# A change to a kernel

A Trainium2 kernel in raw Bass. Each change is traced through the code before it is run; then its result is given, and at the end why.

## The inputs

From the reference program:

~~~python
D_MODEL = 2048
BATCH = 1
SEQ = 256
DEPTH = 2
DIFF_HEADS = 6
DIFF_HD = 64
DIFF_VD = 2 * DIFF_HD
GLA_HEADS = 4
GLA_DK = 64
GLA_DV = 128
GLA_GATE_RANK = 16
GLA_TAU = 16.0
GLA_CHUNK = 64
MLA_HEADS = 6
MLA_Q_RANK = 512
MLA_KV_RANK = 256
MLA_NOPE = 128
MLA_ROPE = 64
MLA_VD = 128
ROPE_THETA = 10000.0
D_FF = 5632
Q_BLOCK = 128
EPS = 1e-6
IN_SPLIT_SIZES = (
    DIFF_HEADS * 2 * DIFF_HD,
    DIFF_HEADS * 2 * DIFF_HD,
    DIFF_HEADS * DIFF_VD,
    GLA_HEADS * GLA_DK,
    GLA_HEADS * GLA_DK,
    GLA_HEADS * GLA_DV,
    GLA_GATE_RANK,
    GLA_HEADS * GLA_DV,
    MLA_Q_RANK,
    MLA_KV_RANK,
    MLA_ROPE,
)
IN_COLS = sum(IN_SPLIT_SIZES)
MIX_WIDTH = DIFF_HEADS * DIFF_VD + GLA_HEADS * GLA_DV + MLA_HEADS * MLA_VD
kernel_name = "hybrid_diffattn_gla_mla_parallel_heads"
_drawn_inputs = setup_inputs
def setup_inputs(seed: int = 0) -> dict:
    key = jax.random.key(seed)
    ks = jax.random.split(key, 24)
    f32 = jnp.float32
    def w(k, shape, fan_in):
        return jax.random.normal(k, shape, f32) * (fan_in ** -0.5)
    def gain(k, shape):
        return 1.0 + 0.02 * jax.random.normal(k, shape, f32)
    return {
        "x": jax.random.normal(ks[0], (BATCH, SEQ, D_MODEL), f32),
        "positions": jnp.broadcast_to(jnp.arange(SEQ, dtype=jnp.int32), (BATCH, SEQ)),
        "attn_norm": gain(ks[1], (DEPTH, D_MODEL)),
        "w_in": w(ks[2], (DEPTH, D_MODEL, IN_COLS), D_MODEL),
        "diff_lambda_q1": 0.1 * jax.random.normal(ks[3], (DEPTH, DIFF_HD), f32),
        "diff_lambda_k1": 0.1 * jax.random.normal(ks[4], (DEPTH, DIFF_HD), f32),
        "diff_lambda_q2": 0.1 * jax.random.normal(ks[5], (DEPTH, DIFF_HD), f32),
        "diff_lambda_k2": 0.1 * jax.random.normal(ks[6], (DEPTH, DIFF_HD), f32),
        "diff_subln": gain(ks[7], (DEPTH, DIFF_VD)),
        "gla_gate_w": w(ks[8], (DEPTH, GLA_GATE_RANK, GLA_HEADS * GLA_DK), GLA_GATE_RANK),
        "gla_gate_b": 0.01 * jax.random.normal(ks[9], (DEPTH, GLA_HEADS * GLA_DK), f32),
        "gla_norm": gain(ks[10], (DEPTH, GLA_DV)),
        "mla_q_norm": gain(ks[11], (DEPTH, MLA_Q_RANK)),
        "mla_w_q_b": w(ks[12], (DEPTH, MLA_Q_RANK, MLA_HEADS * (MLA_NOPE + MLA_ROPE)), MLA_Q_RANK),
        "mla_kv_norm": gain(ks[13], (DEPTH, MLA_KV_RANK)),
        "mla_w_kv_b": w(ks[14], (DEPTH, MLA_KV_RANK, MLA_HEADS * (MLA_NOPE + MLA_VD)), MLA_KV_RANK),
        "w_out": w(ks[15], (DEPTH, MIX_WIDTH, D_MODEL), MIX_WIDTH),
        "ffn_norm": gain(ks[16], (DEPTH, D_MODEL)),
        "w_gate": w(ks[17], (DEPTH, D_MODEL, D_FF), D_MODEL),
        "w_up": w(ks[18], (DEPTH, D_MODEL, D_FF), D_MODEL),
        "w_down": w(ks[19], (DEPTH, D_FF, D_MODEL), D_FF),
        "final_norm": gain(ks[20], (D_MODEL,)),
    }
def setup_inputs(seed=0):
    import zlib
    import numpy as np
    out = dict(_drawn_inputs(seed))
    spreads = {}
    factors = {'diff_subln': 4.107,
     'gla_gate_b': 8.0,
     'gla_norm': 6.468,
     'mla_q_norm': 8.0,
     'mla_kv_norm': 8.0,
     'ffn_norm': 2.921,
     'final_norm': 2.873}
    for name, (base, spread) in spreads.items():
        noise = np.random.default_rng([zlib.crc32(name.encode()), seed]).standard_normal(out[name].shape)
        drawn = base * np.exp(spread * noise) if base else spread * noise
        out[name] = __import__('jax').numpy.asarray(drawn.astype(out[name].dtype))
    for name, factor in factors.items():
        out[name] = (out[name] * factor).astype(out[name].dtype)
    return out
~~~

## The kernel

This version passes the check below. Parts that the changes do not touch are left out, as marked.

~~~python
from contextlib import ExitStack
import numpy as np
import concourse.bass as bass
from concourse import mybir
F32 = mybir.dt.float32
F32R = mybir.dt.float32r
U8 = mybir.dt.uint8
I32 = mybir.dt.int32
ALU = mybir.AluOpType
ACT = mybir.ActivationFunctionType
AX = mybir.AxisListType
P = 128
D_MODEL, SEQ, DEPTH = 2048, 256, 2
# ... lines 14 to 17 left out
NT = SEQ // P
KT = D_MODEL // P
FT = D_FF // P
NCH = 512
FF_CHUNKS = D_FF // NCH
LEAD = 3
# ... lines 24 to 42 left out
U_OUT = U_LATE + 4 * len(LATE)
U_FF = U_OUT + 4 * (D_MODEL // NCH)
BODY = 8 + D_MODEL // NCH
U_SECOND = U_FF + 8
U_BODY = U_SECOND + BODY
FIRST_SET = 1
LOOP_FROM = 2
U_PEEL = U_BODY + BODY * (FF_CHUNKS - 1 - LOOP_FROM)
U_LAST = U_PEEL + BODY
UNITS = U_LAST + D_MODEL // NCH
ADDS = NT * (D_MODEL // NCH)
X_ADDS = ADDS * (1 + FF_CHUNKS)
QUADS = UNITS // 4
R_MLA = len(EARLY) // 2
R_LATE = R_MLA + MLA_PAIRS
R_OUT = R_LATE + len(LATE) // 2
R_FF = R_OUT + 2
OUT_KT = [[6, 7, 8, 9], [10, 11, 12, 13], [14, 15, 0, 1], [2, 3, 4, 5]]
LEVELS = [64, 32, 16, 8, 4, 2, 1, 0]
# ... lines 62 to 70 left out
SCORE_BANK = [4, 5, 5, 6, 6, 6]
# ... lines 72 to 75 left out
def mix_bank(kt):
    k = [first for _, first in MIX_AT].index(kt)
    return (5 if k % 2 == 0 else 4) if k < len(MIX_EARLY) else 6 + k % 2
def hooks():
    at = {}
# ... lines 81 to 110 left out
    for n, kt in MIX_AT:
# ... lines 112 to 125 left out
    for steps in at.values():
        steps.sort(key=lambda step: order.index(step[0]) if step[0] in order else 0)
    return at
HOOKS = hooks()
# ... lines 130 to 136 left out
def norm_bank(layer, which, r):
    return (6, 7, 6, 7, 6, 7, 4, 5)[r] if layer and which == "norm1" else 4 + r % 4
def bank_rounds():
    used = {b: 0 for b in (4, 5, 6, 7)}
# ... lines 141 to 146 left out
    for layer in range(DEPTH):
# ... lines 148 to 156 left out
ROUND = bank_rounds()
# ... lines 158 to 178 left out
assert A_END <= ARENA
K_ID, K_INV, K_LAM, K_END = 0, P, P + MLA_ROPE // 2, P + MLA_ROPE // 2 + 2 * DEPTH
# ... lines 181 to 194 stand in the diff
LAST_BANK = [{(t, c): ((5, 7), (4, 6), (0, 1), (2, 3))[c][t:t + 1] + ((4, 4, 6, 8)[c],) for c in range(4) for t in range(NT)},
             {(t, c): ((5, 7, 4, 6), (0, 1, 2, 3))[t][c:c + 1] + ((4, 6, 8)[t * (1 + c // 2)],) for c in range(4) for t in range(NT)}]
TWO_PI = [int(2 * np.pi * 2 ** n) / 2 ** n - int(2 * np.pi * 2 ** (n - 7)) / 2 ** (n - 7) for n in (4, 11, 18, 25, 32)]
ROUNDER = 12582912.0
def program(nc, x, positions, w_in, w_q_b, w_kv_b, w_out, w_gate, w_up, w_down, gate_w, gains, rows,
            final_norm, consts, levels, causal, out):
    with ExitStack() as ctx:
        def sem(name):
            return ctx.enter_context(nc.semaphore(name))
# ... lines 204 to 212 left out
        def arena(name, shape, dt, word):
            return place(name, shape, dt, arena_at + 4 * word)
# ... lines 215 to 243 left out
        e = [arena(f"e{i}", [P, 3 * P], F32, at) for i, at in enumerate((A_E1, A_E2, A_ATT, A_ATT + 3 * P))]
        pt = [arena(f"pt{i}", [P, 3 * P], F32, at) for i, at in enumerate((A_PT, A_KL, A_KL + 3 * P))]
# ... lines 246 to 259 stand in the diff
        xt_hi = place("xt_hi", [P, KT, SEQ], F32R, xt_at)
        xt_lo = place("xt_lo", [P, KT, SEQ], F32R, xt_at + 4 * KT * SEQ)
# ... lines 262 to 273 left out
        resid = sb("resid", [P, NT, D_MODEL], F32)
        stage = [place(f"stage{i}", [P, 4 * NCH], F32, stage_at + 16 * NCH * i) for i in range(4)]
        w_lo = [place(f"w_lo{i}", [P, 4 * NCH], F32R, stage_at + 16 * NCH * i) for i in range(4)]
        w_hi = [sb(f"w_hi{i}", [P, 4 * NCH], F32R) for i in range(4)]
# ... lines 278 to 295 left out
        bank = [ctx.enter_context(nc.psum_tensor(f"bank{i}", [P, NCH], F32)) for i in range(8)]
        full = [sem(f"full{s}") for s in range(4)]
# ... lines 298 to 302 left out
        lo_made = [sem(f"lo_made{s}") for s in range(4)]
        used = [sem(f"used{s}") for s in range(4)]
# ... lines 305 to 307 left out
        bank_free = {b: sem(f"bank_free{b}") for b in (4, 5, 6, 7)}
# ... lines 309 to 312 left out
        x_added = sem("x_added")
# ... lines 314 to 320 left out
        gate_neg, gate_ln, gate_silu = sem("gate_neg"), sem("gate_ln"), sem("gate_silu")
        span_made, decay_made, level_made = sem("span_made"), sem("decay_made"), sem("level_made")
        gla_mixed, diff_mixed = sem("gla_mixed"), sem("diff_mixed")
        masked, exped, probs_made = sem("masked"), sem("exped"), sem("probs_made")
        sums_inverted = sem("sums_inverted")
        lam_dot, lam_exp = sem("lam_dot"), sem("lam_exp")
        silu_made, act_made = sem("silu_made"), sem("act_made")
        turned, ft_hi_made, ft_lo_made = sem("turned"), sem("ft_hi_made"), sem("ft_lo_made")
        xs_raw, xs_hi_made, xs_made = sem("xs_raw"), sem("xs_hi_made"), sem("xs_made")
# ... lines 330 to 335 stand in the diff
        def e_of(j):
            return (e[j % 2],) if j < MLA_HEADS else e[2 * (j % 2):2 * (j % 2) + 2]
        def mixed(kt):
            if kt - kt % 2 in MIX_EARLY:
                return mix_hi, mix_lo, kt - MIX_EARLY[0]
            return xt_hi, xt_lo, kt
# ... lines 342 to 347 left out
        def projected(t, col, n):
            return pd[:, t, col:col + n] if col < C_GQ else p2c(t, col, n)
# ... lines 350 to 362 stand in the diff
            if n < U_MLA:
                c, kts = EARLY_UNITS[n]
                return len(kts), EARLY[c][1]
# ... lines 366 to 372 left out
        def _(sp):
            def load_x(c):
                part = slice(c * NCH, (c + 1) * NCH)
# ... lines 376 to 384 left out
            def load(quad, n, sources, second_first=False):
                s = n % 4
                kts, cols = unit_shape(n)
                view = stage[s][:, 0:kts * cols].rearrange("p (k n) -> p k n", k=kts)
                sp.wait_ge(used[s], quad + 1)
                parts = []
                for src in sources:
                    at, m = sum(n_rows for _, n_rows, _ in parts), src.shape[0] // P
                    parts.append((at, m, src))
                for at, m, src in reversed(parts) if second_first else parts:
                    sp.dma_start(view[:, at:at + m, :], src.rearrange("(k p) n -> p k n", p=P)).then_inc(full[s], 16)
# ... lines 396 to 399 left out
            for layer in range(DEPTH):
                def quad(n):
                    return layer * QUADS + n // 4
                for n, (c, kts) in enumerate(EARLY_UNITS):
# ... lines 404 to 412 left out
                    if n == 7:
                        sp.wait_ge(squared, layer * 16 + 8)
                        sp.dma_start(row_sb[:, :], rows[layer].to_broadcast([P, W_END])).then_inc(rows_in, 16)
                        sp.dma_start(gw_sb[:, :], gate_w[layer]).then_inc(rows_in, 16)
                for h in range(MLA_PAIRS):
                    n = U_MLA + 2 * h
                    for k, (w, tiles) in enumerate(((w_q_b, 4), (w_kv_b, 2))):
                        cols = unit_shape(n + k)[1]
                        load(quad(n + k), n + k, halves_of(w, layer, range(tiles), cols * h, cols))
                for n in range(U_LATE, U_OUT):
# ... lines 423 to 434 stand in the diff
                        load(quad(n0 + i) + turn, n0 + i,
                             halves_of(w, layer, range(4 * (i % 4), 4 * (i % 4) + 4), f * NCH, NCH))
# ... lines 437 to 441 left out
                def load_sets(n0, turn, f):
                    for i in range(8):
# ... lines 444 to 446 left out
                        view = stage[s][:, :].rearrange("p (b n) -> p b n", b=4)
# ... lines 448 to 482 left out
        def _(pe):
# ... lines 484 to 487 left out
            for layer in range(DEPTH):
                def need(s, per_layer, k):
                    pe.wait_ge(s, layer * per_layer + k)
# ... lines 491 to 493 left out
                def copied(key, b):
                    pe.wait_ge(bank_free[b], ROUND[layer, key][b] + 2)
# ... lines 496 to 501 left out
                def unit(n, kts, parity, operand, first, last, turn=0, norm=None, midway=()):
# ... lines 503 to 509 left out
                    for i, kt in enumerate(kts):
# ... lines 511 to 532 left out
                        for t in range(NT):
# ... lines 534 to 538 left out
                            mm = pe.matmul(acc, b, wh[:, i, :], start=False, stop=last and i == len(kts) - 1)
                    mm.then_inc(used[s], 1)
                def normed(kt):
                    return xt_hi, xt_lo, kt
                def acc_taken(parity, r):
                    if r == 0:
                        if layer:
                            need(x_added, X_ADDS, NT * (3 + parity))
                        return
                    if r <= R_OUT:
# ... lines 549 to 555 stand in the diff
                        if at == 0 and which == "norm1":
                            pe.wait_ge(x_in[r // 2], 16)
                        else:
                            pe.wait_ge(x_added, at * X_ADDS + NT * (r // 2 + 1) + (ADDS if which == "norm2" else 0))
                        b = norm_bank(at, which, r)
                        pe.wait_ge(bank_free[b], ROUND[at, (which, r)][b] + 1)
                        ps = bank[b]
                        for i in range(2):
                            for t in range(NT):
                                kt = 2 * r + i
                                mm = transpose(ps[:, i * SEQ + t * P:i * SEQ + (t + 1) * P],
# ... lines 567 to 748 left out
                def hook(n):
                    for name, arg in HOOKS.get(n, []):
                        if name in steps:
                            steps[name](arg)
# ... lines 753 to 762 left out
                for h in range(MLA_PAIRS):
                    for kv in range(2):
                        mla_unit(h, kv)
                        hook(U_MLA + 2 * h + kv)
                for c in range(len(LATE)):
                    acc_taken(c % 2, R_LATE + c // 2)
                    for u in range(4):
# ... lines 770 to 785 stand in the diff
                    for half, b in enumerate(banks):
                        for i in range(2):
                            for t in range(NT):
                                j = 2 * half + i
                                mm = transpose(bank[b][:, i * SEQ + t * P:i * SEQ + (t + 1) * P],
                                               act_sb[:, t, j * P:(j + 1) * P])
                        mm.then_inc(turned, 1)
                def hidden_in(f):
                    pe.wait_ge(ft_lo_made, layer * (2 * FF_CHUNKS) + 2 * f + 2)
                def added(f, n):
                    pe.wait_ge(x_added, layer * X_ADDS + 2 * ADDS + f * ADDS + n)
                def gate_up(f, n0):
                    for half in range(2):
                        if n0 == U_FF:
                            acc_taken(half, R_FF)
                        else:
                            pe.wait_ge((silu_made, act_made)[half], layer * (FF_CHUNKS * NT) + NT * f)
                        for u in range(4):
                            unit(n0 + 4 * half + u, range(4 * u, 4 * u + 4), half, normed, u == 0, u == 3,
                                 norm="norm2" if n0 == U_FF and half == 0 else None)
                            if n0 == U_FF and half == 0 and u == 0:
# ... lines 807 to 818 stand in the diff
                    s = n % 4
                    pe.wait_ge(lo_made[s], made(layer * QUADS + n // 4, n) + turn)
                    raw = [(blocks(w_hi[s])[:, b, :], blocks(w_lo[s])[:, b, :]) for b in range(4)]
# ... lines 822 to 828 stand in the diff
                    product(7, mixed_x[0], summed[1], first or own, last)
                    product(5, mixed_x[2], summed[0], first or own, last)
                    if first:
# ... lines 832 to 938 left out
        def _(act):
            count = [0]
            def link(ins):
                count[0] += 1
                ins.then_inc(act_chain, 1)
                return count[0]
# ... lines 945 to 948 left out
            def round_unit(quad, n):
                s = n % 4
                kts, cols = unit_shape(n)
                act.wait_ge(full[s], made(quad, n) * 32)
                act.activation(w_hi[s][:, 0:kts * cols], stage[s][:, 0:kts * cols], ACT.Copy).then_inc(hi_made[s], 1)
# ... lines 954 to 958 left out
            for layer in range(DEPTH):
                count[0] = 0
                def need(s, per_layer, k):
                    act.wait_ge(s, layer * per_layer + k)
# ... lines 963 to 965 left out
                def complete(n):
                    need(used[n % 4], QUADS, n // 4 + 2)
# ... lines 968 to 974 left out
                def squares_of(c, done):
                    for t in range(NT):
                        square(t, c, done + NT * c + t + 1, done + NT * c + t)
                def norm_hi(which, rounds, at):
                    g0 = G_ATTN if which == "norm1" else G_FFN
                    for r in rounds:
                        b = norm_bank(at, which, r)
                        act.wait_ge(bank_full[b], ROUND[at, (which, r)][b] + 1)
                        for i in range(2):
                            kt = 2 * r + i
                            act.activation(xt_hi[:, kt, :], bank[b][:, i * SEQ:(i + 1) * SEQ], ACT.Copy,
                                           scale=gain_sb[:, at, g0 + kt:g0 + kt + 1]).then_inc(xt_hi_made, 1)
# ... lines 987 to 1012 left out
                def norm2():
                    for r in range(KT // 2):
                        if r in (KT // 4, KT // 4 + 2):
                            n = U_FF + (r - KT // 4) // 2 + 1
                            round_unit(layer * QUADS + n // 4, n)
                        norm_hi("norm2", [r], layer)
                    squares_of(3, ADDS)
# ... lines 1020 to 1086 left out
                def head_exp(j):
# ... lines 1088 to 1092 left out
                    for branch in range(1 if j < MLA_HEADS else 2):
                        for t in range(NT):
                            k = 4 * (j % 2) + 2 * branch + t
                            part = e_of(j)[branch][:, t * P:t * P + (t + 1) * P]
                            last = act.activation(part, part, ACT.Exp, bias=nmx[:, k:k + 1], scale=scale,
                                                  accum_out=esum[:, k:k + 1])
                    last.then_inc(exped, 1)
                def head_turn(j):
                    ps = bank_in(("head_turn", j), 4)
                    act.activation(pt[PT_OF[j]][:, :], ps[:, 0:3 * P], ACT.Copy).then_inc(bank_free[4], 1)
                def mix_turn(kt0):
                    ps = bank_in(("mix_turn", kt0), mix_bank(kt0))
                    hi, _, at = mixed(kt0)
                    act.activation(hi[:, at:at + 2, :].rearrange("p a b -> p (a b)"), ps[:, :], ACT.Copy)\
                       .then_inc(xt_hi_made, 2)
                steps = {"evac": evac, "angles": angles_made, "qa_rms": qa_rms, "qa_turn": qa_turn,
                         "mla_q": mla_q, "mla_kv": mla_kv,
# ... lines 1110 to 1135 stand in the diff
                        round_unit(quad, n)
                        if between:
                            between()
                        return
                    s = n % 4
                    act.wait_ge(full[s], made(quad, n) * 32)
                    act.activation(w_hi[s][:, 0:3 * NCH], stage[s][:, 0:3 * NCH], ACT.Copy).then_inc(raw_hi_made, 1)
                    if between:
                        between()
# ... lines 1145 to 1150 stand in the diff
                        if i == 1 and n0 != U_FF:
                            ff_turn(f - 1, TURN_BANKS, 0)
                        if i == 3:
                            if n0 == U_FF:
                                need(rstd_made, len(POW), POW["norm2"] + 1)
                            act.wait_ge(used[3], layer * QUADS + (n0 + 3) // 4 + 2)
                            for t in range(NT):
# ... lines 1158 to 1164 stand in the diff
                        if i == SETS[-1] + 1:
                            act.wait_ge(used[SETS[-1] % 4], layer * QUADS + (n0 + SETS[-1]) // 4 + 2 + turn)
                            act.activation(kept[0][:, :], bank[4][:, :], ACT.Copy).then_inc(first_kept, 1)
# ... lines 1168 to 1222 left out
                def need(s, per_layer, k):
                    pool.wait_ge(s, layer * per_layer + k)
# ... lines 1225 to 1245 left out
        def _(vec):
            count = [0]
            def rest_of_unit(quad, n):
                s = n % 4
                kts, cols = unit_shape(n)
                vec.wait_ge(hi_made[s], made(quad, n))
                vec.tensor_tensor(w_lo[s][:, 0:kts * cols], stage[s][:, 0:kts * cols],
                                  w_hi[s][:, 0:kts * cols].bitcast(F32), ALU.subtract).then_inc(lo_made[s], 1)
# ... lines 1254 to 1262 left out
            for layer in range(DEPTH):
                count[0] = 0
                def need(s, per_layer, k):
                    vec.wait_ge(s, layer * per_layer + k)
                def link(ins):
                    count[0] += 1
                    ins.then_inc(vec_chain, 1)
                    need(vec_chain, VEC_LINKS, count[0])
# ... lines 1271 to 1277 left out
                def complete(n):
                    need(used[n % 4], QUADS, n // 4 + 2)
                def copied(key, b):
                    vec.wait_ge(bank_free[b], ROUND[layer, key][b] + 2)
# ... lines 1282 to 1285 left out
                def norm_lo(which, rounds, at):
                    g0, seen = (G_ATTN, 0) if which == "norm1" else (G_FFN, 1)
                    for r in rounds:
                        b = norm_bank(at, which, r)
                        vec.wait_ge(bank_full[b], ROUND[at, (which, r)][b] + 1)
                        vec.wait_ge(xt_hi_made, at * 48 + 32 * seen + 2 * r + 2)
                        for i in range(2):
                            kt = 2 * r + i
                            ins = vec.scalar_tensor_tensor(xt_lo[:, kt, :], bank[b][:, i * SEQ:(i + 1) * SEQ],
                                                           gain_sb[:, at, g0 + kt:g0 + kt + 1],
                                                           xt_hi[:, kt, :].bitcast(F32), ALU.mult, ALU.subtract)
                        ins.then_inc(bank_free[b], 1)
                def mean_square(seen):
                    need(squared, 2 * ADDS, ADDS * seen + ADDS)
                    link(vec.tensor_reduce(ms[:, 0:NT], ssq[:, :, :], AX.X, ALU.add))
                    scaled(NT, D_MODEL, ms[:, 0:NT])
# ... lines 1302 to 1322 left out
                def norm2():
                    for r in range(KT // 2):
                        if r in (KT // 4, KT // 4 + 2):
                            n = U_FF + (r - KT // 4) // 2 + 1
                            rest_of_unit(layer * QUADS + n // 4, n)
                        norm_lo("norm2", [r], layer)
                    mean_square(1)
# ... lines 1330 to 1448 left out
                def gla_gated(_):
# ... lines 1450 to 1452 left out
                    for t in range(NT):
# ... lines 1454 to 1458 left out
                        ins = vec.tensor_tensor(p2c(t, C_GV, NCH), p2c(t, C_GV, NCH), p2c(t, C_GO, NCH), ALU.mult)
# ... lines 1460 to 1499 left out
                def head_norm(j):
# ... lines 1501 to 1517 left out
                    for t in range(NT):
                        a, b = (x[:, t * P:t * P + (t + 1) * P] for x in e_of(j))
                        ins = vec.scalar_tensor_tensor(a, a, rsum[:, t:t + 1], b, ALU.mult, ALU.subtract)
# ... lines 1521 to 1542 left out
                def diff_scale(g):
                    need(rstd_made, len(POW), POW[f"diff{g}"] + 1)
                    for t in range(NT):
# ... lines 1546 to 1549 left out
                        ins = vec.tensor_tensor(o, o, w, ALU.mult)
# ... lines 1551 to 1560 left out
                steps = {"evac": evac, "angles": angles_made, "qa_rms": qa_rms, "qa_scale": qa_scale,
# ... lines 1562 to 1569 left out
                def add_to_resid(c, parity, n):
                    complete(n)
                    for t in range(NT):
# ... lines 1573 to 1602 stand in the diff
                        if between:
                            between()
                        rest_of_unit(quad, n)
# ... lines 1606 to 1609 left out
                    vec.wait_ge(full[s], made(quad, n) * 32)
# ... lines 1611 to 1615 left out
                    vec.tensor_tensor(x[:, 2, :], w[:, 3, :], w[:, 0, :], ALU.add).then_inc(sums_made, 1)
# ... lines 1617 to 1620 left out
                    vec.tensor_tensor(w_lo[s][:, 0:3 * NCH], stage[s][:, 0:3 * NCH], w_hi[s][:, 0:3 * NCH].bitcast(F32),
                                      ALU.subtract)
                    vec.wait_ge(hi_made[s], made(quad, n))
                    vec.tensor_tensor(w_lo[s][:, 3 * NCH:], stage[s][:, 3 * NCH:], w_hi[s][:, 3 * NCH:].bitcast(F32),
# ... lines 1625 to 1639 stand in the diff
                            prepare(n0 + i + LEAD)
# ... lines 1641 to 1650 stand in the diff
                            for t in range(NT):
                                vec.wait_ge(silu_made, layer * (FF_CHUNKS * NT) + f * NT + t + 1)
                                vec.scalar_tensor_tensor(act_sb[:, t, :], bank[2 + t][:, :], rstd_x[:, t:t + 1],
# ... lines 1654 to 1656 left out
                def combine(f, n0, turn):
# ... lines 1658 to 1660 left out
                    first, both, gate1, up0, up1 = kept[0], kept[1], kept[2], kept[3], kept[4]
# ... lines 1662 to 1777 left out
    for layer in range(DEPTH):
        first = 0.8 - 0.6 * np.exp(-0.3 * layer)
# ... lines 1780 to 1806 left out
~~~

## The check

Each version is built for the chip and then run in the instruction-level simulator with its race detector on. The run must end, and the outputs must be finite and agree with the reference within bounds. A version can fail by a data race, a semaphore race, a deadlock, NaN or inf, wrong values, a read of memory that it has not written, or a refusal by the build. The simulator fills memory that was never written with NaN and refuses most reads of bytes that still belong to an earlier tile.

## Change 1, to the kernel above

~~~diff
--- before.py
+++ after.py
@@ -181,14 +181,17 @@
 G_ATTN, G_FFN, G_QA, G_KVA, G_BIAS, G_END = 0, KT, 2 * KT, 2 * KT + 4, 2 * KT + 6, 2 * KT + 8
 W_SUB, W_GLA, W_LAM, W_END = 0, P, 2 * P, 2 * P + 4 * DIFF_HD
 NEG = -1e30
-ACT_LINKS, VEC_LINKS = 9, 68
+ACT_LINKS, VEC_LINKS = 9, 72
 SET_CHUNKS = FF_CHUNKS - FIRST_SET
 SETS = (0, 3, 4, 6)
 PAIRS = (1, 2, 5, 7)
 K_SET = len(SETS)
 SECOND_SETS, SECOND_PAIRS = (3, 4, 6), (0, 1, 2, 5, 7)
 SECOND_TILES = (8, 9), (10, 11), (12, 13), (3, 7), (14, 15)
-N_SETS = len(SECOND_SETS) + K_SET * (FF_CHUNKS - LOOP_FROM)
+OUT_SETS, OUT_PAIRS = (0, 2, 3, 5), (1, 4, 6, 7)
+OUT_TILES = 4, 6, 8, 10
+U_PAIR = U_OUT + 8
+N_SETS = len(OUT_SETS) + len(SECOND_SETS) + K_SET * (FF_CHUNKS - LOOP_FROM)
 DOWN_BANKS = (4, 6), (5, 7), (0, 1), (2, 3)
 TURN_BANKS = 4, 6
 LAST_ORDER = [[(t, c) for c in range(4) for t in range(NT)], [(t, c) for t in range(NT) for c in range(4)]]
@@ -246,14 +249,16 @@
         xn = arena("xn", [P, NT, D_MODEL], F32, 16 * SEQ)
         f_hi = [arena(f"f_hi{i}", [P, 4, SEQ], F32R, 4 * SEQ * (2 * i)) for i in range(2)]
         f_lo = [arena(f"f_lo{i}", [P, 4, SEQ], F32R, 4 * SEQ * (2 * i + 1)) for i in range(2)]
+        SUMS_AT, SUMS_HI_AT = (42, 48, 54, 0, 6, 49), (60, 66, 72, 55, 61, 67)
         xs_hi = arena("xs_hi", [P, 4, K_SET, P], F32R, 16 * SEQ)
         xs_lo = arena("xs_lo", [P, 4, K_SET, P], F32R, 24 * SEQ)
         xs = arena("xs", [P, 4, K_SET, P], F32, 24 * SEQ)
         kept = [arena(f"kept{i}", [P, NCH], F32, 32 * SEQ + NCH * i) for i in range(5)]
-        sums = [arena(f"sums{i}", [P, 3, NCH], F32, 42 * SEQ + 3 * NCH * i) for i in range(3)]
-        sums_lo = [arena(f"sums_lo{i}", [P, 3, NCH], F32R, 42 * SEQ + 3 * NCH * i) for i in range(3)]
-        sums_hi = [arena(f"sums_hi{i}", [P, 3, NCH], F32R, 60 * SEQ + 3 * NCH * i) for i in range(3)]
-        x_whole = arena("x_whole", [P, 2 * K_SET, SEQ], F32, 60 * SEQ)
+        sums = [arena(f"sums{i}", [P, 3, NCH], F32, at * SEQ) for i, at in enumerate(SUMS_AT)]
+        sums_lo = [arena(f"sums_lo{i}", [P, 3, NCH], F32R, at * SEQ) for i, at in enumerate(SUMS_AT)]
+        sums_hi = [arena(f"sums_hi{i}", [P, 3, NCH], F32R, at * SEQ) for i, at in enumerate(SUMS_HI_AT)]
+        x_whole = arena("x_whole", [P, 2 * K_SET, SEQ], F32, 73 * SEQ)
+        out_sums = [arena(f"out_sums{i}", [P, NCH], F32, 73 * SEQ + NCH * i) for i in range(5)]
         stage_x = arena("stage_x", [P, 4 * NCH], F32, 60 * SEQ)
         w_lo_x = arena("w_lo_x", [P, 4 * NCH], F32R, 60 * SEQ)
         w_hi_x = arena("w_hi_x", [P, 4 * NCH], F32R, 68 * SEQ)
@@ -330,6 +335,7 @@
         sum_chain, sums_made, raw_hi_made = sem("sum_chain"), sem("sums_made"), sem("raw_hi_made")
         first_kept, combined, combine_chain = sem("first_kept"), sem("combined"), sem("combine_chain")
         gate_made, up_made = sem("gate_made"), sem("up_made")
+        out_kept, out_chain, out_added, out_half = sem("out_kept"), sem("out_chain"), sem("out_added"), sem("out_half")
         positions_made, angles, waves = sem("positions_made"), sem("angles"), sem("waves")
         act_chain, vec_chain = sem("act_chain"), sem("vec_chain")
         stored = sem("stored")
@@ -350,13 +356,17 @@
         def made(quad, n):
             return quad + 1 - (n % 4 < 2)
         def sets_of(n):
-            return SECOND_SETS if n < U_BODY else SETS
+            return OUT_SETS if n < U_FF else SECOND_SETS if n < U_BODY else SETS
         def in_set(n):
+            if n < U_FF:
+                return n - U_PAIR in OUT_SETS
             return U_SECOND <= n < U_LAST and (n - U_SECOND) % BODY in sets_of(n)
         def sums_of(n):
-            return sets_of(n).index((n - U_SECOND) % BODY) % 3
+            return 3 + OUT_SETS.index(n - U_PAIR) % 3 if n < U_FF else sets_of(n).index((n - U_SECOND) % BODY) % 3
         def set_index(n):
-            q = sets_of(n).index((n - U_SECOND) % BODY)
+            if n < U_FF:
+                return OUT_SETS.index(n - U_PAIR)
+            q = len(OUT_SETS) + sets_of(n).index((n - U_SECOND) % BODY)
             return q if n < U_BODY else len(SECOND_SETS) + (n - U_BODY) // BODY * K_SET + q
         def unit_shape(n):
             n %= UNITS
@@ -423,12 +433,23 @@
                     i = n - U_LATE
                     col, cols = LATE[i // 4]
                     load(quad(n), n, halves_of(w_in, layer, range(4 * (i % 4), 4 * (i % 4) + 4), col, cols), i == 0)
-                for pair in range(2):
-                    for i in range(8):
-                        n = U_OUT + 8 * pair + i
-                        load(quad(n), n, [part for kts in (OUT_KT[i // 2][:2], OUT_KT[i // 2][2:])
-                                          for part in [w_out[layer, kts[0] * P:(kts[1] + 1) * P,
-                                                             bass.ds((2 * pair + i % 2) * NCH, NCH)]]])
+                for i in range(8):
+                    n = U_OUT + i
+                    load(quad(n), n, [w_out[layer, kts[0] * P:(kts[1] + 1) * P, bass.ds(i % 2 * NCH, NCH)]
+                                      for kts in (OUT_KT[i // 2][:2], OUT_KT[i // 2][2:])])
+                for i in range(8):
+                    n = U_PAIR + i
+                    s = n % 4
+                    sp.wait_ge(used[s], quad(n) + 1)
+                    view = stage[s][:, :].rearrange("p (b n) -> p b n", b=4)
+                    for part in range(2):
+                        src = w_out[layer, :, (2 + part) * NCH:(3 + part) * NCH]
+                        if in_set(n):
+                            src = src.rearrange("(h k p) n -> p h k n", h=4, p=P)[:, 0:4:3, OUT_SETS.index(i), :]
+                        else:
+                            m = OUT_TILES[OUT_PAIRS.index(i)]
+                            src = src.rearrange("(k p) n -> p k n", p=P)[:, m:m + 2, :]
+                        sp.dma_start(view[:, 2 * part:2 * part + 2, :], src).then_inc(full[s], 16)
                 def load_gate_up(n0, turn, f):
                     for i in range(8):
                         w = w_gate if i < 4 else w_up
@@ -549,7 +570,7 @@
                         need(acc_out_act[parity], R_OUT, r)
                         need(acc_out_vec[parity], R_OUT, r)
                     else:
-                        need(x_added, X_ADDS, ADDS + NT * (2 * (r - 1 - R_OUT) + parity + 1))
+                        need(x_added, X_ADDS, 2 * ADDS)
                 def norm_turn(which, rounds, at=None):
                     at = layer if at is None else at
                     for r in rounds:
@@ -770,16 +791,67 @@
                         n = U_LATE + 4 * c + u
                         unit(n, range(4 * u, 4 * u + 4), c % 2, normed, u == 0, u == 3)
                         hook(n)
-                for pair in range(2):
-                    for i in range(8):
-                        if i < 2:
-                            acc_taken(i, R_OUT + pair)
-                        if pair == 0 and i % 2 == 0:
-                            for kt0 in {kt - kt % 2 for kt in OUT_KT[i // 2]}:
-                                copied(("mix_turn", kt0), mix_bank(kt0))
-                        n = U_OUT + 8 * pair + i
-                        unit(n, OUT_KT[i // 2], i % 2, mixed, i < 2, i >= 6)
-                        hook(n)
+                def blocks(x, n=4):
+                    return x[:, :].rearrange("p (b n) -> p b n", b=n)
+                def product(b, x, w, start, stop):
+                    pe.matmul(bank[b][:, :], x[0], w[0], start=start, stop=False)
+                    pe.matmul(bank[b][:, :], x[0], w[1], start=False, stop=False)
+                    return pe.matmul(bank[b][:, :], x[1], w[0], start=False, stop=stop)
+                for i in range(8):
+                    if i < 2:
+                        acc_taken(i, R_OUT)
+                    if i % 2 == 0:
+                        for kt0 in {kt - kt % 2 for kt in OUT_KT[i // 2]}:
+                            copied(("mix_turn", kt0), mix_bank(kt0))
+                    n = U_OUT + i
+                    unit(n, OUT_KT[i // 2], i % 2, mixed, i < 2, i >= 6)
+                    hook(n)
+                def mixed_token(t, kt):
+                    hi, lo, at = mixed(kt)
+                    return hi[:, at, t * P:(t + 1) * P], lo[:, at, t * P:(t + 1) * P]
+                def out_set(n, q):
+                    s = n % 4
+                    pe.wait_ge(lo_made[s], made(layer * QUADS + n // 4, n))
+                    raw = [(blocks(w_hi[s])[:, b, :], blocks(w_lo[s])[:, b, :]) for b in range(4)]
+                    summed = [(sums_hi[sums_of(n)][:, b, :], sums_lo[sums_of(n)][:, b, :]) for b in range(3)]
+                    mixed_x = [(xs_hi[:, b, q, :], xs_lo[:, b, q, :]) for b in range(4)]
+                    first, last = q == 0, q == len(OUT_SETS) - 1
+                    if first:
+                        need(xs_made, 2, 1)
+                        for r in range(4):
+                            b = norm_bank(layer, "norm2", r)
+                            pe.wait_ge(bank_free[b], ROUND[layer, ("norm2", r)][b] + 1)
+                    product(7, mixed_x[0], summed[1], first, last)
+                    product(5, mixed_x[2], summed[0], first, last)
+                    if first:
+                        need(x_added, X_ADDS, ADDS + NT)
+                    product(0, mixed_token(0, q), raw[0], first, False)
+                    product(1, mixed_x[3], raw[2], first, False)
+                    if first:
+                        need(x_added, X_ADDS, ADDS + 2 * NT)
+                    product(2, mixed_token(1, q), summed[2], first, False)
+                    product(4, mixed_token(0, 12 + q), raw[1], first, last)
+                    product(6, mixed_x[1], raw[3], first, last).then_inc(used[s], 1)
+                def out_pair(n, m):
+                    s = n % 4
+                    pe.wait_ge(lo_made[s], made(layer * QUADS + n // 4, n))
+                    last = m == len(OUT_PAIRS) - 1
+                    for part in range(2):
+                        for i in range(2):
+                            for t in range(NT):
+                                b = 2 * part + i
+                                mm = product(2 * t + part, mixed_token(t, OUT_TILES[m] + i),
+                                             (blocks(w_hi[s])[:, b, :], blocks(w_lo[s])[:, b, :]),
+                                             2 * t + part == 3 and m + i == 0, last and i == 1)
+                        if last and part == 0:
+                            mm.then_inc(out_half, 1)
+                    mm.then_inc(used[s], 1)
+                for i in range(8):
+                    if i in OUT_SETS:
+                        out_set(U_PAIR + i, OUT_SETS.index(i))
+                    else:
+                        out_pair(U_PAIR + i, OUT_PAIRS.index(i))
+                    hook(U_PAIR + i)
                 norm_turn("norm2", range(KT // 4))
                 def ff_turn(f, banks):
                     pe.wait_ge(act_made, layer * (FF_CHUNKS * NT) + NT * f + NT)
@@ -807,12 +879,6 @@
                                 norm_turn("norm2", range(KT // 4, KT // 2))
                             if half == 0 and u == 1 and n0 != U_FF:
                                 ff_turn(f - 1, TURN_BANKS)
-                def blocks(x, n=4):
-                    return x[:, :].rearrange("p (b n) -> p b n", b=n)
-                def product(b, x, w, start, stop):
-                    pe.matmul(bank[b][:, :], x[0], w[0], start=start, stop=False)
-                    pe.matmul(bank[b][:, :], x[0], w[1], start=False, stop=False)
-                    return pe.matmul(bank[b][:, :], x[1], w[0], start=False, stop=stop)
                 def token(t, kt):
                     return tuple(x[:, kt, t * P:(t + 1) * P] for x in (xt_hi, xt_lo))
                 def set_unit(n, q, f, turn, first, last, own=False):
@@ -822,7 +888,7 @@
                     summed = [(sums_hi[sums_of(n)][:, b, :], sums_lo[sums_of(n)][:, b, :]) for b in range(3)]
                     mixed_x = [(xs_hi[:, b, q, :], xs_lo[:, b, q, :]) for b in range(4)]
                     if first or own:
-                        pe.wait_ge(xs_made, layer + 1)
+                        pe.wait_ge(xs_made, 2 * layer + 2)
                     if first:
                         pe.wait_ge(act_made, layer * (FF_CHUNKS * NT) + NT * f)
                         added(f - 2, 4)
@@ -1110,26 +1176,6 @@
                          "gla_turn": gla_turn, "gla_decay": gla_decay, "gla_silu": gla_silu, "level_exp": level_exp,
                          "rope_turn": rope_turn, "diff_turn": diff_turn, "head_exp": head_exp,
                          "head_turn": head_turn, "mix_turn": mix_turn}
-                if layer == 0:
-                    opening()
-                for n in range(U_FF):
-                    if layer and n < 2:
-                        norm_hi("norm1", range(4 + 2 * n, 6 + 2 * n), layer)
-                        if n == 0:
-                            squares_of(3, 0)
-                    for name, arg in HOOKS.get(n, []):
-                        if name in steps:
-                            steps[name](arg)
-                    if (1 if layer == 0 else 0) <= n < U_FF - LEAD + 1:
-                        round_unit(layer * QUADS + (n + LEAD) // 4, n + LEAD)
-                    if n >= U_OUT and (n - U_OUT) % 8 >= 6 and n < U_FF - 1:
-                        squares_of(2 * ((n - U_OUT) // 8) + (n - U_OUT) % 2, ADDS)
-                norm2()
-                def ff_turn(f, banks, to):
-                    for half, b in enumerate(banks):
-                        act.wait_ge(turned, layer * (2 * FF_CHUNKS) + 2 * f + half + 1)
-                        dst = f_hi[to][:, 2 * half:2 * half + 2, :].rearrange("p a b -> p (a b)")
-                        act.activation(dst, bank[b][:, :], ACT.Copy).then_inc(ft_hi_made, 1)
                 def prepare(n, turn=0, sets=0, between=None):
                     quad = layer * QUADS + n // 4 + turn
                     if not in_set(n):
@@ -1145,6 +1191,32 @@
                     act.wait_ge(sums_made, layer * N_SETS + set_index(n) + 1 + sets)
                     act.activation(w_hi[s][:, 3 * NCH:], stage[s][:, 3 * NCH:], ACT.Copy)
                     act.activation(sums_hi[sums_of(n)][:, :, :], sums[sums_of(n)][:, :, :], ACT.Copy).then_inc(hi_made[s], 1)
+                if layer == 0:
+                    opening()
+                for n in range(U_FF):
+                    if layer and n < 2:
+                        norm_hi("norm1", range(4 + 2 * n, 6 + 2 * n), layer)
+                        if n == 0:
+                            squares_of(3, 0)
+                    for name, arg in HOOKS.get(n, []):
+                        if name in steps:
+                            steps[name](arg)
+                    if (1 if layer == 0 else 0) <= n < U_FF - LEAD + 1:
+                        prepare(n + LEAD)
+                    if n == U_OUT + 5:
+                        need(xs_raw, 2, 1)
+                        act.activation(xs_hi[:, :, :, :], xs[:, :, :, :], ACT.Copy).then_inc(xs_hi_made, 1)
+                    if n == U_PAIR + OUT_SETS[-1]:
+                        complete(n)
+                        act.activation(out_sums[0][:, :], bank[4][:, :], ACT.Copy).then_inc(out_kept, 1)
+                    if n >= U_OUT and (n - U_OUT) % 8 >= 6 and n < U_FF - 1:
+                        squares_of(2 * ((n - U_OUT) // 8) + (n - U_OUT) % 2, ADDS)
+                norm2()
+                def ff_turn(f, banks, to):
+                    for half, b in enumerate(banks):
+                        act.wait_ge(turned, layer * (2 * FF_CHUNKS) + 2 * f + half + 1)
+                        dst = f_hi[to][:, 2 * half:2 * half + 2, :].rearrange("p a b -> p (a b)")
+                        act.activation(dst, bank[b][:, :], ACT.Copy).then_inc(ft_hi_made, 1)
                 def gate_up(f, n0):
                     for i in range(8):
                         prepare(n0 + i + LEAD)
@@ -1158,7 +1230,7 @@
                                 act.activation(act_sb[:, t, :], bank[t][:, :], ACT.Silu, scale=rstd_x[:, t:t + 1])\
                                    .then_inc(silu_made, 1)
                         if i == 5 and n0 == U_FF:
-                            act.wait_ge(xs_raw, layer + 1)
+                            act.wait_ge(xs_raw, 2 * layer + 2)
                             act.activation(xs_hi[:, :, :, :], xs[:, :, :, :], ACT.Copy).then_inc(xs_hi_made, 1)
                 def gate_up_sets(f, n0, turn=0, sets=0):
                     for i in range(8):
@@ -1573,30 +1645,6 @@
                         part = resid[:, t, c * NCH:(c + 1) * NCH]
                         vec.tensor_tensor(part, bank[2 * parity + t][:, :], part, ALU.add)\
                            .then_inc(x_added, 1)
-                if layer == 0:
-                    opening()
-                for n in range(U_FF):
-                    if layer and n < 2:
-                        norm_lo("norm1", range(4 + 2 * n, 6 + 2 * n), layer)
-                        if n == 1:
-                            mean_square(0)
-                    if n >= U_OUT and (n - U_OUT) % 8 >= 6:
-                        pair, c = (n - U_OUT) // 8, (n - U_OUT) % 2
-                        add_to_resid(2 * pair + c, c, n)
-                    for name, arg in HOOKS.get(n, []):
-                        if name in steps:
-                            steps[name](arg)
-                    if (1 if layer == 0 else 0) <= n < U_FF - LEAD + 1:
-                        rest_of_unit(layer * QUADS + (n + LEAD) // 4, n + LEAD)
-                norm2()
-                def ff_turn(f, banks, to):
-                    for half, b in enumerate(banks):
-                        vec.wait_ge(turned, layer * (2 * FF_CHUNKS) + 2 * f + half + 1)
-                        vec.wait_ge(ft_hi_made, layer * (2 * FF_CHUNKS) + 2 * f + half + 1)
-                        at = slice(2 * half, 2 * half + 2)
-                        vec.tensor_tensor(f_lo[to][:, at, :].rearrange("p a b -> p (a b)"), bank[b][:, :],
-                                          f_hi[to][:, at, :].rearrange("p a b -> p (a b)").bitcast(F32), ALU.subtract)\
-                           .then_inc(ft_lo_made, 1)
                 def prepare(n, turn=0, sets=0, between=None):
                     quad = layer * QUADS + n // 4 + turn
                     if not in_set(n):
@@ -1625,15 +1673,84 @@
                                       ALU.subtract)
                     vec.tensor_tensor(sums_lo[sums_of(n)][:, :, :], x[:, :, :], sums_hi[sums_of(n)][:, :, :].bitcast(F32),
                                       ALU.subtract).then_inc(lo_made[s], 1)
-                def mixed_tokens():
-                    link(vec.tensor_tensor(x_whole[:, :, :], xt_hi[:, 0:2 * K_SET, :].bitcast(F32),
-                                           xt_lo[:, 0:2 * K_SET, :].bitcast(F32), ALU.add))
+                def mix_sums():
+                    link(vec.tensor_tensor(x_whole[:, 0:4, :], xt_hi[:, 0:4, :].bitcast(F32), xt_lo[:, 0:4, :].bitcast(F32),
+                                           ALU.add))
+                    link(vec.tensor_tensor(x_whole[:, 4:8, :], xt_hi[:, 12:16, :].bitcast(F32),
+                                           xt_lo[:, 12:16, :].bitcast(F32), ALU.add))
+                    sums_of_tokens()
+                def sums_of_tokens():
                     part = {(t, h): x_whole[:, K_SET * h:K_SET * (h + 1), t * P:(t + 1) * P]
                             for t in range(NT) for h in range(2)}
                     link(vec.tensor_tensor(xs[:, 0, :, :], part[1, 1], part[0, 1], ALU.subtract))
                     link(vec.tensor_tensor(xs[:, 1, :, :], part[1, 0], xs[:, 0, :, :], ALU.subtract))
                     vec.tensor_tensor(xs[:, 2, :, :], part[1, 1], part[1, 0], ALU.subtract)
                     vec.tensor_tensor(xs[:, 3, :, :], part[0, 0], xs[:, 1, :, :], ALU.subtract).then_inc(xs_raw, 1)
+                def token_rests(nth):
+                    need(xs_raw, 2, nth)
+                    need(xs_hi_made, 2, nth)
+                    vec.tensor_tensor(xs_lo[:, :, :, :], xs[:, :, :, :], xs_hi[:, :, :, :].bitcast(F32), ALU.subtract)\
+                       .then_inc(xs_made, 1)
+                def combine_out():
+                    complete(U_PAIR + OUT_SETS[-1])
+                    need(out_kept, 1, 1)
+                    first, both, col2, col3, last = out_sums
+                    vec.tensor_tensor(both[:, :], bank[6][:, :], first[:, :], ALU.subtract).then_inc(out_chain, 1)
+                    need(out_chain, 3, 1)
+                    vec.tensor_tensor(col2[:, :], bank[7][:, :], both[:, :], ALU.add).then_inc(out_chain, 1)
+                    vec.tensor_tensor(col3[:, :], bank[5][:, :], both[:, :], ALU.add)
+                    need(out_chain, 3, 2)
+                    vec.tensor_tensor(last[:, :], bank[5][:, :], col2[:, :], ALU.add).then_inc(out_chain, 1)
+                    need(out_chain, 3, 3)
+                    for t, c, x, op in ((0, 2, first, ALU.add), (1, 2, col2, ALU.subtract), (0, 3, col3, ALU.add),
+                                        (1, 3, last, ALU.add)):
+                        cols = resid[:, t, c * NCH:(c + 1) * NCH]
+                        vec.tensor_tensor(cols, cols, x[:, :], op).then_inc(out_added, 1)
+                def add_pair():
+                    need(out_added, 4, 4)
+                    for c in (2, 3):
+                        if c == 2:
+                            need(out_half, 1, 1)
+                        else:
+                            complete(U_FF - 1)
+                        for t in range(NT):
+                            cols = resid[:, t, c * NCH:(c + 1) * NCH]
+                            vec.tensor_tensor(cols, bank[2 * t + c - 2][:, :], cols, ALU.add).then_inc(x_added, 1)
+                if layer == 0:
+                    opening()
+                for n in range(U_FF):
+                    if layer and n < 2:
+                        norm_lo("norm1", range(4 + 2 * n, 6 + 2 * n), layer)
+                        if n == 1:
+                            mean_square(0)
+                    if n == U_OUT + 6:
+                        token_rests(1)
+                    if U_OUT + 6 <= n < U_PAIR:
+                        add_to_resid(n % 2, n % 2, n)
+                    if n == U_PAIR + OUT_SETS[-1] + 1:
+                        combine_out()
+                    if n == U_FF - 1:
+                        add_pair()
+                    for name, arg in HOOKS.get(n, []):
+                        if name in steps:
+                            steps[name](arg)
+                    if (1 if layer == 0 else 0) <= n < U_FF - LEAD + 1:
+                        prepare(n + LEAD)
+                    if n == U_OUT + 5:
+                        mix_sums()
+                norm2()
+                def ff_turn(f, banks, to):
+                    for half, b in enumerate(banks):
+                        vec.wait_ge(turned, layer * (2 * FF_CHUNKS) + 2 * f + half + 1)
+                        vec.wait_ge(ft_hi_made, layer * (2 * FF_CHUNKS) + 2 * f + half + 1)
+                        at = slice(2 * half, 2 * half + 2)
+                        vec.tensor_tensor(f_lo[to][:, at, :].rearrange("p a b -> p (a b)"), bank[b][:, :],
+                                          f_hi[to][:, at, :].rearrange("p a b -> p (a b)").bitcast(F32), ALU.subtract)\
+                           .then_inc(ft_lo_made, 1)
+                def mixed_tokens():
+                    link(vec.tensor_tensor(x_whole[:, :, :], xt_hi[:, 0:2 * K_SET, :].bitcast(F32),
+                                           xt_lo[:, 0:2 * K_SET, :].bitcast(F32), ALU.add))
+                    sums_of_tokens()
                 def gate_up(f, n0):
                     for i in range(8):
                         if i < 7:
@@ -1641,10 +1758,7 @@
                         if i == 4:
                             mixed_tokens()
                         if i == 6:
-                            vec.wait_ge(xs_raw, layer + 1)
-                            vec.wait_ge(xs_hi_made, layer + 1)
-                            vec.tensor_tensor(xs_lo[:, :, :, :], xs[:, :, :, :], xs_hi[:, :, :, :].bitcast(F32), ALU.subtract)\
-                               .then_inc(xs_made, 1)
+                            token_rests(2)
                         if i == 7:
                             need(rstd_made, len(POW), POW["norm2"] + 1)
                             vec.wait_ge(used[3], layer * QUADS + (n0 + 7) // 4 + 2)
~~~

### Trace

1. The hunks in order.
 - Constants: `VEC_LINKS` goes from 68 to 72; `OUT_SETS`, `OUT_PAIRS`, `OUT_TILES` and `U_PAIR` are new; `N_SETS` grows by 4.
 - Arena: six `sums`/`sums_hi` places, `x_whole` moved to 73*SEQ, and `out_sums` added.
 - Semaphores: `out_kept`, `out_chain`, `out_added`, `out_half`.
 - Helpers: `sets_of`, `in_set`, `sums_of`, `set_index` learn the out units.
 - SP: the second eight out units load columns 2 and 3 together.
 - `acc_taken`: the last branch waits `2 * ADDS`.
 - PE: `out_set` (banks 0, 1, 2, 4, 5, 6, 7), `out_pair` (banks 0 to 3), `xs_made` renumbered to two per layer.
 - ACT: `prepare` moved up, an `xs_hi` copy added, and the bank 4 copy into `out_sums[0]`.
 - Vector: `mix_sums`, `token_rests`, `combine_out` (reads banks 5, 6, 7), `add_pair`, and a new loop.

2. Arena sums, in units of SEQ words. A `sums` tile is 3*512 words, or 6 units. The new places are 0..6, 6..12, 49..55 and, for the high parts, 55..61, 61..67, 67..73. They are disjoint from `xs_hi` at 16..24, `xs` at 24..32 and `x_whole` at 73..81. `out_sums` spans 73..83 over `x_whole`, which is dead once `xs` is made. Part of what else lives in those words, and where the arena ends, stand in left-out lines.

3. Do the load indices match the products? `"(h k p) n -> p h k n"` with `[:, 0:4:3, q, :]` gives row tiles q and 12+q. Part 0 fills blocks 0 and 1 (column 2), and part 1 fills blocks 2 and 3 (column 3). `out_set` pairs `mixed_token(0, q)` with `raw[0]` and `mixed_token(0, 12 + q)` with `raw[1]`, which agrees. There are two DMAs of 16, and `made(...) * 32` expects 32 per unit. `OUT_TILES` 4, 6, 8, 10 with i in 0..1 cover tiles 4 to 11. All sixteen tiles are used once.

4. Link counts. `mix_sums` links twice, and `sums_of_tokens` links twice inside it: four more, and 68+4 is 72. `xs_raw`, `xs_hi_made` and `xs_made` are each incremented twice per layer, and the waits use `need(..., 2, 1)`, `need(..., 2, 2)` and `2 * layer + 2`. These agree.

5. Are the tokens ready when `mix_sums` runs? Vector calls it at n = U_OUT+5, after that trip's hooks. PE waits `copied(("mix_turn", kt0), ...)` before unit U_OUT+6, so every mix turn lies in a hook at or before U_OUT+5, and Vector has issued its half by then. Whether tiles 0..3 and 12..15 live in `xt_hi` rather than `mix_hi` depends on `MIX_EARLY`, which is left out.

6. Start of the out sets. With q = 0, PE waits `xs_made`, then for r in 0..3 `bank_free[b]` at `ROUND[layer, ("norm2", r)][b] + 1`, so banks 4 to 7 are free of mix turns. Banks 0 and 1 wait `ADDS + NT` = 10, banks 2 and 3 wait `ADDS + 2 * NT` = 12. Bank 3 starts in `out_pair` with m = 0 at U_PAIR+1, after those waits. The start flag `2 * t + part == 3 and m + i == 0` is true once. Banks 5 and 7 close in unit U_PAIR+5, as do 4 and 6 (`last` is q == 3).

7. Does anything block forever around the tail? ACT at n = U_PAIR+6 calls `squares_of(2, ADDS)`, which needs the column 2 adds. Vector makes them in `add_pair` at n = U_FF-1 after `out_half`, which PE gives midway through U_PAIR+7. That unit's `lo_made` comes from `prepare` at n = U_OUT+12 on both engines. The last loop trip that prepares is U_FF-3, so no Vector step between needs the blocked ACT. `combine_out` needs `out_kept`, which ACT gives at n = U_OUT+13. No cycle.

8. Who reads banks 4 to 7 after the sets? ACT: `complete(n)` for U_PAIR+5, then `act.activation(out_sums[0][:, :], bank[4][:, :], ACT.Copy).then_inc(out_kept, 1)`. Vector at n = U_PAIR+6: `combine_out` reads `bank[6]`, `bank[7]` and `bank[5]` twice, incrementing `out_chain` and then `out_added`. None of these reads increments `bank_free`.

9. Who writes those banks next? After the loop over i in 0..7, PE calls `norm_turn("norm2", range(KT // 4))`, r = 0..3, with `norm_bank` giving `4 + r % 4`, so banks 4, 5, 6, 7. Its two printed waits are:
 - `x_added` at `NT * (r // 2 + 1) + ADDS`: 10 for r = 0, 1 and 12 for r = 2, 3 in layer 0. PE already waited for 10 and 12 in step 6, because `add_to_resid` ran at U_OUT+6 and U_OUT+7.
 - `bank_free[b]` at `ROUND[...] + 1`: the very values waited in step 6.
 Both are satisfied before the first out set finishes, so neither orders the transposes after the copy or after `combine_out`.

10. Could an order come indirectly? Between U_PAIR+5 and `norm_turn`, PE waits only `lo_made` for U_PAIR+6 and U_PAIR+7. Those come from Vector trips U_OUT+11 and U_OUT+12, before `combine_out` at U_OUT+14, and their ACT halves precede the `out_kept` copy at U_OUT+13. `out_kept`, `out_chain` and `out_added` are never waited by PE. The wait that would carry `add_pair`, `acc_taken`'s `2 * ADDS`, belongs to `gate_up`, after `norm_turn`. A hook in those two units could hold a wait; hooks are unchanged code, and most of their lines are left out.

11. Consequence. PE may transpose residual tiles 0 and 1 into bank 4 while ACT still reads the bank 4 product, and tiles 2 to 7 into banks 5, 6, 7 while Vector reads them. The Trainium skill's PSUM page says TensorE writing a bank and quadrant that another engine is reading is not arbitrated and raises a collision. The former code had no reader of banks 4 to 7 here beyond those that the `bank_free` waits cover.

12. Remaining places. `add_pair` reads banks 0 and 2 after `out_half`, while PE's part 1 writes only banks 1 and 3. `combine_out` reads one PSUM operand per instruction, and its chain orders `both`, `col2` and `last`; `need(out_added, 4, 4)` orders the two updates of the residual columns.

13. Weighing. The unordered pair in steps 8 to 10 holds on every schedule, in layer 0 already, and a detector that goes by ordering should report it at the first `norm_turn` for norm2. Unseen arena tenants and `MIX_EARLY` are lesser doubts. The expected result is a data race on banks 4 to 7 between the PE transposes and the ACT and Vector reads of the out sums.

Verdict before the run: it fails with a data race (chance of passing: 7 in 100).

### Result

The version failed with a data race.

~~~text
PsumBankConflict: PSUM bank conflict (core 0): PE WRITE(bank4) and the earlier Activation READ(bank4) both use PSUM bank 4, partitions 0-31, and nothing orders them: the earlier instruction is Activation instruction #234 and engine PE is only synchronized with Activation instructions through #232.
Prior Instruction I-9278 : ACT Activation wait:S[used1]>=18 out=[dt.float32@out_sums0_120_set:[[512, 128], [1, 512]]] in=[dt.float32@bank4_set:[[512, 128], [1, 512]], 0, 1, 0] func=ActivationFunctionType.Copy  update:S[out_kept]++1
Current Instruction I-3767 :  PE Matmult wait:S[bank_free4]>=20 out=[dt.float32@bank4_set:[[512, 128], [1, 128]]] in=[dt.float32@k_sb_set:[[164, 128], [1, 128]], dt.float32@resid_set:[[4096, 128], [1, 128]]] start_tensor_calc=True stop_tensor_calc=True is_transpose=True tile_size=(128, 128) tile_position=(0, 0) 
~~~

## Trying a fix

Steps 8 to 10 found it: the message's Activation READ(bank4), #234, updates `out_kept`, PE is synchronized only through #232, and the transpose's wait of 20 on `bank_free4` is the old one. PE needs waits for that copy and for `combine_out`'s reads of banks 5, 6 and 7; one place before `norm_turn` serves all four banks.

~~~diff
--- before.py
+++ after.py
@@ -853,4 +853,6 @@
                         out_pair(U_PAIR + i, OUT_PAIRS.index(i))
                     hook(U_PAIR + i)
+                need(out_kept, 1, 1)
+                need(out_chain, 3, 3)
                 norm_turn("norm2", range(KT // 4))
                 def ff_turn(f, banks):
~~~

`out_kept` covers the bank 4 copy. The third `out_chain` increment comes from the last PSUM read in `combine_out`, behind the reads of banks 6, 7 and 5. Neither producer needs a norm2 transpose: both need only unit U_PAIR+5, so no cycle appears. Both counts are per layer, one and three. The main doubt is a second fault hidden behind the first, in unseen arena tenants or `MIX_EARLY`. Chance of passing: 77 in 100.

The patched version passed the check.

The pass confirms that the two waits put PE's norm2 transposes behind the reads of banks 4 to 7; the patched version was not run on a chip. The patch cures the fault and keeps the whole change. It gives up one overlap: the bank 4 transpose, which needs only the ACT copy, now also waits for Vector's reads. The forecast's "both need only unit U_PAIR+5" omits `combine_out`'s own `need(out_kept, 1, 1)`, which adds no cycle.

## Why change 1 failed

The deciding rule is from the Trainium skill's page on PSUM: a TensorE write and another engine's read of one bank and quadrant must be ordered, since the hardware does not arbitrate. Before the change the printed out units accumulated through `unit` and `add_to_resid` read banks 0 to 3, so the old waits sufficed. A chip would be exposed to a collision whenever ACT or Vector ran late; not run.

The trace in hindsight. The trace's verdict was right. Steps 8 to 10 decided it and hold, as do the counts of 10 and 12 for `x_added` in layer 0 and the last prepares for the out units at U_OUT+11 and U_OUT+12.

Step 2 rested on left-out lines for the arena's tenants and end, step 5 for `MIX_EARLY`, and step 10 partly on unprinted hooks. The message confirms that no hook supplied the order. The patched version keeps the arena, the links and the mix sums, so those doubts close as far as the simulator goes. Step 11's reads of banks 5, 6 and 7 are not in the message; the printed waits leave them just as unordered, and no run tested them alone.

To carry over. When a change adds readers of a PSUM bank, check that the next TensorE write to the same quadrants of that bank comes after a wait, direct or through another engine, that those reads must precede; a repeated wait on a value already reached before the reads does not order the write after them.
